# A change to a kernel

A Trainium2 kernel in Tile for eight cores. Each change is traced through the code before it is run; then its result is given, and at the end why.

## The inputs

From the reference program:

~~~python
D_MODEL = 1024
BATCH = 1
SEQ = 1024
DEPTH = 2
HEAD_DIM = 64
NORM_EPS = 1e-6
A_HEADS = 8
A_WIDTH = A_HEADS * HEAD_DIM
LORA_W = 64
LORA_A = 64
LNX_EPS = 64e-5
B_GROUPS = 8
B_GROUP_DIM = 64
B_WIDTH = B_GROUPS * B_GROUP_DIM
CHUNK = 128
GMLP_LN_EPS = 1e-5
EVEN_MIX = A_WIDTH + B_WIDTH
SHIFT_W = 3 * A_WIDTH + LORA_W + LORA_A
EVEN_IN = SHIFT_W + 2 * B_WIDTH + EVEN_MIX
C_HEADS = 16
C_KV_HEADS = 2
C_GROUP = C_HEADS // C_KV_HEADS
WINDOW = 128
ODD_MIX = C_HEADS * HEAD_DIM
KV_W = C_KV_HEADS * HEAD_DIM
ODD_IN = ODD_MIX + 2 * KV_W + ODD_MIX
N_EVEN = (DEPTH + 1) // 2
N_ODD = DEPTH // 2
kernel_name = "hybrid_rwkv7_gmlp_swa_adaln"
_drawn_inputs = setup_float32
def setup_float32(seed: int = 0) -> dict:
    key = jax.random.key(0)
    ks = jax.random.split(key, 32)
    f32 = jnp.float32
    nrm = lambda k, shape, s: (jax.random.normal(k, shape, f32) * s).astype(f32)
    D = D_MODEL
    return {
        "x": nrm(ks[0], (BATCH, SEQ, D), 1.0),
        "c": nrm(ks[1], (BATCH, D), 1.0),
        "ada_w": nrm(ks[2], (DEPTH, D, 3 * D), 0.2 * D ** -0.5),
        "ada_b": nrm(ks[3], (DEPTH, 3 * D), 0.1),
        "norm_g": 1.0 + nrm(ks[4], (DEPTH, D), 0.02),
        "e_w_in": nrm(ks[5], (N_EVEN, D, EVEN_IN), D ** -0.5),
        "e_mu": jax.random.uniform(ks[6], (N_EVEN, SHIFT_W), f32),
        "e_w0": -0.5 + nrm(ks[7], (N_EVEN, A_WIDTH), 0.5),
        "e_w_up": nrm(ks[8], (N_EVEN, LORA_W, A_WIDTH), 0.5 * LORA_W ** -0.5),
        "e_a0": nrm(ks[9], (N_EVEN, A_WIDTH), 0.5),
        "e_a_up": nrm(ks[10], (N_EVEN, LORA_A, A_WIDTH), 0.5 * LORA_A ** -0.5),
        "e_k_k": 0.85 + nrm(ks[11], (N_EVEN, A_WIDTH), 0.05),
        "e_k_a": 1.0 + nrm(ks[12], (N_EVEN, A_WIDTH), 0.05),
        "e_r_k": nrm(ks[13], (N_EVEN, A_HEADS, HEAD_DIM), 0.1),
        "e_lnx_g": 1.0 + nrm(ks[14], (N_EVEN, A_WIDTH), 0.02),
        "e_lnx_b": nrm(ks[15], (N_EVEN, A_WIDTH), 0.02),
        "e_sg_ln_g": 1.0 + nrm(ks[16], (N_EVEN, B_WIDTH), 0.02),
        "e_sg_ln_b": nrm(ks[17], (N_EVEN, B_WIDTH), 0.02),
        "e_sg_w": nrm(ks[18], (N_EVEN, B_GROUPS, CHUNK, CHUNK), CHUNK ** -0.5),
        "e_sg_b": 1.0 + nrm(ks[19], (N_EVEN, B_GROUPS, CHUNK), 0.02),
        "e_w_out": nrm(ks[20], (N_EVEN, EVEN_MIX, D), EVEN_MIX ** -0.5),
        "o_w_in": nrm(ks[21], (N_ODD, D, ODD_IN), D ** -0.5),
        "o_sinks": nrm(ks[22], (N_ODD, C_HEADS), 0.5),
        "o_w_out": nrm(ks[23], (N_ODD, ODD_MIX, D), ODD_MIX ** -0.5),
        "final_g": 1.0 + nrm(ks[24], (D,), 0.02),
    }
def setup_float32(seed=0):
    import zlib
    import numpy as np
    out = dict(_drawn_inputs(seed))
    spreads = {}
    factors = {'norm_g': 8.0,
     'e_w0': 28.672,
     'e_w_up': 64.0,
     'e_a0': 3.509,
     'e_a_up': 3.916,
     'e_k_k': 64.0,
     'e_k_a': 8.0,
     'e_r_k': 3.348,
     'e_lnx_g': 64.0,
     'e_lnx_b': 181.674,
     'e_sg_ln_g': 64.0,
     'e_sg_ln_b': 64.0,
     'e_sg_b': 64.0,
     'o_sinks': 200.0,
     'final_g': 22.121,
     'e_sg_w': 3.733,
     'o_w_in': 8.0,
     'o_w_out': 8.0}
    for name, (base, spread) in spreads.items():
        noise = np.random.default_rng([zlib.crc32(name.encode()), seed]).standard_normal(out[name].shape)
        drawn = base * np.exp(spread * noise) if base else spread * noise
        out[name] = __import__('jax').numpy.asarray(drawn.astype(out[name].dtype))
    for name, factor in factors.items():
        out[name] = (out[name] * factor).astype(out[name].dtype)
    return out
def setup_inputs():
    return {k: jnp.asarray(v).astype(jnp.bfloat16) for k, v in setup_float32(0).items()}
~~~

## The kernel

This version passes the check below. Parts that the changes do not touch are left out, as marked.

~~~python
import numpy as np
import ml_dtypes
import concourse.bass as bass
from concourse import mybir
BF = mybir.dt.bfloat16
F32 = mybir.dt.float32
FR = mybir.dt.float32r
I32 = mybir.dt.int32
ALU = mybir.AluOpType
ACTF = mybir.ActivationFunctionType
AX = mybir.AxisListType
ALL8 = ("core_a", "core_b", "hbm")
# ... lines 13 to 61 left out
def _alibi():
    slopes = (2.0 ** (-8.0 * np.arange(1, 17, dtype=np.float32) / 16)).astype(np.float64)
    rows = np.zeros((7, 16, 128), np.float64)
    def split(v):
        parts = []
        for _ in range(3):
# ... lines 68 to 72 left out
        rows[i] = h[:, None]
# ... lines 74 to 76 left out
    rows[6] = 1.0
# ... lines 78 to 81 left out
def kernel(tc, ins, outs):
    nc = tc.nc
    out = outs[0][0]
    G8 = [list(range(8))]
# ... lines 86 to 91 left out
    pid_v = nc.vector.partition_id()
    with tc.sbuf_pool(name="sb", bufs=1) as P, tc.sbuf_pool(name="wk", bufs=1) as W, tc.psum_pool(name="ps", bufs=6) as PS:
        def bank(dt=F32, n=512, parts=128):
            return PS.tile([parts, n], dt, name="pst", tag="pst", bufs=5)
        def pbank(n=512):
            return PS.tile([128, n], F32, name="psp", tag="psp", bufs=3)
        def V3(ap, a):
            return ap.rearrange("p (a b) -> p a b", a=a)
        def rsq(y, x, name, its=2):
            nc.vector.tensor_scalar(y.bitcast(I32), x.bitcast(I32), -0.5, 1597463007.0, ALU.mult, ALU.add)
            t = W.tile([128, int(np.prod(x.shape[1:]))], F32, name="nt" + name, tag="nt" + name)
            t = t[0:x.shape[0]]
            if len(x.shape) == 3:
                t = V3(t, x.shape[1])
            for _ in range(its):
                nc.vector.tensor_tensor(t, y, y, ALU.mult)
                nc.vector.scalar_tensor_tensor(t, t, -0.5, x, ALU.mult, ALU.mult)
                nc.vector.scalar_tensor_tensor(y, t, 1.5, y, ALU.add, ALU.mult)
# ... lines 110 to 129 left out
        ones = P.tile([128, 128], BF, name="ones")
        nc.vector.memset(ones[:], 1.0)
        ones32 = P.tile([128, 128], F32, name="ones32")
        nc.vector.memset(ones32[:], 1.0)
        onesr = P.tile([128, 128], FR, name="onesr")
        nc.vector.tensor_copy(onesr[:], ones[:])
        id32 = P.tile([128, 128], F32, name="id32")
        nc.vector.tensor_copy(id32[:], ident)
        mhalf = P.tile([128, 1], F32, name="mhalf")
        nc.gpsimd.memset(mhalf[:], -0.5)
        def pw(y, x):
            nc.gpsimd.tensor_tensor(y, x, mhalf[0:y.shape[0], :].to_broadcast(list(y.shape)), ALU.pow)
        wraw = P.tile([128, 8, 576], BF, name="wraw", tag="wraw")
        win = ins["e_w_in"][0]
        mu = ins["e_mu"]
        def wslice(c, src):
# ... lines 146 to 152 stand in the diff
            nc.gpsimd.dma_start(stage2[3 + i:4 + i, :].rearrange("p (a b) -> p a b", a=2), src.unsqueeze(1).to_broadcast([1, 2, 64]))
        rows = P.tile([1, 192], BF, name="rows")
        sgw = P.tile([128, 128], BF, name="sgw")
        vec = P.tile([128, 2, 64], BF, name="vec")
        def late_loads(after):
# ... lines 158 to 162 left out
            def w_(c, col0):
                wslice(c, win[:, bass.ds(pid * 64 + col0, 64)])
            w_(0, 512)
            xload(nc.sync, 4, 2)
            d(stage2[0:1, 0:64], mu[0:1, bass.ds(pid * 64 + 512, 64)])
            d(stage2[1:2, 0:64], mu[0:1, bass.ds(pid * 64, 64)])
            d(stage2[1:2, 64:128], mu[0:1, bass.ds(pid * 64 + 1024, 64)])
            d(stage2[0:1, 64:128], mu[0:1, 1600:1664])
            d(stage2[2:3, :], mu[0:1, 1536:1664])
            d(stage2[9:17, :], ins["final_g"][:].rearrange("(k p) -> k p", p=128))
# ... lines 173 to 179 stand in the diff
            w_(320, 2688)
            w_(384, 3200)
            d(rows[:, 64:192], ins["e_sg_b"][0])
            d(sgw[:], ins["e_sg_w"][0, 0])
            for i, n in enumerate(("e_sg_ln_g", "e_sg_ln_b")):
                d(vec[:, i, :], ins[n][0].partition_broadcast(128))
        def stage_cols(st, name, n):
            tp = bank(BF, 1024)
# ... lines 188 to 194 left out
        def mod(l, after_mm=lambda: None):
            mp = bank()
# ... lines 197 to 204 left out
            with tc.collective(replica_groups=G8, shared_outs=[modall[l][:]], sems=1) as cc:
                (r,) = cc.sems
                n = cc.remote_dma_broadcast_einops(modall[l][:], mine[:], remote_sem=r, repeat="R p f -> S p R f")
                cc.wait_inc(r, n, acquire=[modall[l][:]], expected_ns=1500)
                if l == 0:
                    late_loads(cc.last_trigger.ins)
        def mod_use(l):
            flat = modall[l][:].rearrange("p r m -> p (r m)")
            gs = P.tile([128, 8], F32, name="gs%d" % l)
            nc.vector.scalar_tensor_tensor(gs[:], flat[:, 8:16], 1.0, cols[:, 6 + 8 * l:14 + 8 * l], ALU.add, ALU.mult)
            return flat[:, 0:8], gs, flat[:, 16:24]
        ss = P.tile([128, 8], F32, name="ss")
        rst = P.tile([128, 8], F32, name="rst")
        xT = P.tile([128, 8, 1024], FR, name="xT", tag="xT")
# ... lines 219 to 278 left out
        def stage2_cols():
            tp = bank(BF, 1024)
# ... lines 281 to 287 left out
            nc.gpsimd.tensor_copy(aup[64:128, :], lup[64:128, :])
        C2ref = {}
        def C2(name, dt=F32, tag=None):
            C2ref[name] = P.tile([128, 512], dt, name=name, tag=tag or name)
# ... lines 292 to 298 stand in the diff
            s = slice(512 * hf, 512 * hf + 512)
            for k in range(ka, kb):
                w = wlow[:, k, c0 - 64:c0 - 64 + n] if lo else whi[:, k, c0:c0 + n]
                nc.tensor.matmul(ps[0:n, :], lhsT=w, rhs=xT[:, k, s], start=(k == 0 and not lo), stop=(k == 7 and last))
        def mixq(i, hf, ps):
            n = MT[i][1]
            q = W.tile([128, 513], F32, name="q", tag="q", bufs=2)
            nc.vector.tensor_tensor(q[0:n, 1:513], ps[0:n, :], rbc[0:n, 512 * hf:512 * hf + 512], ALU.mult)
            if hf == 0:
                nc.vector.tensor_scalar(q[0:n, 0:1], bt[0:n, i:i + 1], -1.0, None, ALU.mult)
                nc.vector.tensor_copy(qcar[0:n, i:i + 1], q[0:n, 512:513])
            else:
                nc.vector.tensor_copy(q[0:n, 0:1], qcar[0:n, i:i + 1])
            t1 = W.tile([128, 512], F32, name="t1", tag="t1", bufs=2)
            nc.scalar.activation(t1[0:n, :], q[0:n, 1:513], ACTF.Identity, scale=omu[0:n, i:i + 1], bias=bt[0:n, i:i + 1])
            return q, t1
        def mixin(i, hf, qt1):
# ... lines 316 to 320 left out
            if i == 0:
                mix(K2[r, :], 0, 64)
                mix(alo[64:128, s], 64, 128)
            elif i == 1:
                mix(R2[r, :], 0, 64)
                mix(V2[r, :], 64, 128)
# ... lines 327 to 341 stand in the diff
        def bc(ap64, n=4):
            return ap64.unsqueeze(1).to_broadcast([128, n, 64])
        def bcl(ap, w=64):
            return ap.unsqueeze(2).to_broadcast([128, ap.shape[1], w])
# ... lines 346 to 349 left out
        def decay():
            pin, pex = bank(), bank()
# ... lines 352 to 355 left out
            nc.scalar.activation(E1[:], pex[:], ACTF.Exp, scale=C1)
            nc.scalar.activation(E2[:], pin[:], ACTF.Exp, scale=-C1)
            dk.append(pin)
# ... lines 359 to 374 left out
        BKh = P.tile([128, 8, 128], BF, name="BKh", tag="BKh")
        Vt = P.tile([128, 8, 64], BF, name="Vt", tag="Vt")
        AR2 = P.tile([128, 2, 512], BF, name="AR2", tag="AR2")
        BK2 = P.tile([128, 2, 512], BF, name="BK2", tag="BK2")
        BH2 = P.tile([128, 2, 512], BF, name="BH2", tag="BH2")
# ... lines 380 to 383 left out
        WU = P.tile([128, 8, 128], BF, name="WU", tag="th")
# ... lines 385 to 389 left out
        def tok(dst, src, eng):
            pt = bank(BF, 1024)
            for jj in range(4):
# ... lines 393 to 401 stand in the diff
            n2 = W.tile([128, 8], F32, name="n2", tag="n2")
            n3 = W.tile([128, 8], F32, name="n3", tag="n3")
            nc.vector.tensor_scalar(n2[:], pn[:, 0:8], 1e-24, None, ALU.max)
            rsq(n3[:], n2[:], "k")
            n3b = W.tile([128, 8, 64], BF, name="n3b", tag="n3b")
            nc.vector.tensor_copy(n3b[:], bcl(n3[:]))
            return n3b
        def knorm2(n3b):
            pkk = bank()
            for jj in range(4):
                nc.tensor.matmul(pkk[:, 128 * jj:128 * jj + 128], lhsT=n3b[:, 2 * jj:2 * jj + 2, :], rhs=ident, start=True, stop=True)
# ... lines 413 to 415 left out
        kmod = C2("kmod")
        def prepA(pkk):
            nc.vector.scalar_tensor_tensor(kkn[:], K2[:], kcol[:, 0:1], pkk[:], ALU.mult, ALU.mult)
# ... lines 419 to 425 left out
        V2b = C2("V2b", BF)
        def prepR():
            nc.vector.tensor_tensor(AR2[:, 1, :], R2[:], E3[:], ALU.mult)
            nc.scalar.copy(V2b[:], V2[:])
        def bonus1():
            rkk = C2("rkk", F32, "s1")
            nc.vector.scalar_tensor_tensor(rkk[:], R2[:], rkc, kmod[:], ALU.mult, ALU.mult)
        same32 = P.tile([128, 128], F32, name="same32")
        def bonus2(pbn, i):
            nc.tensor.matmul(pbn[:, 128 * i:128 * i + 128], lhsT=same32[:], rhs=C2ref["rkk"][:, 128 * i:128 * i + 128], start=True, stop=True)
        def bonus3(pbn):
            nc.vector.tensor_tensor(ypre[:], pbn[:], V2[:], ALU.mult)
            nc.scalar.activation(ypre[:], ypre[:], ACTF.Identity, bias=lxb)
# ... lines 439 to 456 left out
        def matsB(hf, jj):
# ... lines 458 to 471 left out
        def levZ(hf, m):
            pz = bank()
# ... lines 474 to 479 left out
        def levX(hf, m, Z):
            h0 = 4 * hf
            h = slice(h0, h0 + 4)
            pxt = bank()
# ... lines 484 to 491 left out
        def postM(hf):
            h0 = 4 * hf
            pm = bank()
            for i in range(4):
                for p in range(2):
                    nc.tensor.matmul(pm[64 * p:64 * p + 64, 64 * i:64 * i + 64], lhsT=ch(PRD, h0 + i, p, 64, 128), rhs=ch(Vt, h0 + i, p), start=True, stop=True)
            nc.scalar.copy(AMV[:, h0:h0 + 4, 64:128], V3(pm[:, 0:256], 4))
# ... lines 499 to 506 left out
        def postG(hf):
# ... lines 508 to 527 left out
        def chstep(c):
# ... lines 529 to 534 left out
            if c % 8 == 0:
                ybank[c // 8] = bank()
            o = ybank[c // 8][64 * p:64 * p + 64, 64 * (j % 4):64 * (j % 4) + 64]
            nc.tensor.matmul(o, lhsT=ch(PRD, j, p, 0, 64), rhs=ch(WU, j, p, 64, 128), start=True, stop=False)
            nc.tensor.matmul(o, lhsT=ch(PRD, j, p, 128, 192), rhs=ch(Vt, j, p), start=False, stop=False)
            nc.tensor.matmul(o, lhsT=QT[rp, j, :], rhs=sb_, start=False, stop=True)
        def lnorm(src, n, eps, tag, res):
            sm = W.tile([128, n], F32, name="sm" + tag, tag="sm" + tag)
# ... lines 543 to 546 left out
            xc = W.tile([128, n, 64], F32, name="xc" + tag, tag="xc" + tag, bufs=2 if n == 4 else 1)
            nc.vector.tensor_tensor(xc[:], src, bcl(sm[:]), ALU.add)
            s2 = W.tile([128, n, 64], F32, name="s2" + tag, tag="s2" + tag)
            nc.scalar.activation(s2[:], xc[:], ACTF.Square)
            yield
            vr = W.tile([128, n], F32, name="vr" + tag, tag="vr" + tag)
# ... lines 553 to 560 stand in the diff
        gvT = P.tile([64, 1024], F32, name="gvT", tag="gvT")
        uT = P.tile([128, 1024], F32, name="uT", tag="uT")
        def puvz_mm(ps, i, hf, ka, kb):
            for k in range(ka, kb):
                nc.tensor.matmul(ps[:], lhsT=wuz[:, k, 128 * i:128 * i + 128], rhs=xT[:, k, 512 * hf:512 * hf + 512], start=(k == 0), stop=(k == 7))
        def puvz_ev(ps, i, hf):
            s = slice(512 * hf, 512 * hf + 512)
            if i == 0:
                zt = W.tile([128, 512], F32, name="zt", tag="zt")
                nc.vector.tensor_tensor(zt[:], ps[:], rbc[:, s], ALU.mult)
                tz = W.tile([128, 512], F32, name="tz", tag="tz")
                nc.scalar.activation(tz[:], zt[:], ACTF.Tanh, scale=0.5, bias=bth[:])
                nc.scalar.activation(zt[:], zt[:], ACTF.Identity, bias=bt[:, 3:4])
                nc.gpsimd.tensor_tensor(GG[:, s], tz[:], zt[:], ALU.mult)
                nc.gpsimd.tensor_tensor(GG[:, s], GG[:, s], zt[:], ALU.add)
            else:
                nc.vector.tensor_tensor(uT[:, s], ps[:], rbc[:, s], ALU.mult)
                nc.scalar.activation(gvT[:, s], uT[0:64, s], ACTF.Identity, bias=bt[0:64, 4:5])
        def uG():
            nc.scalar.activation(uT[64:128, :], uT[64:128, :], ACTF.Identity, bias=bt[64:128, 4:5])
            nc.gpsimd.tensor_tensor(uT[64:128, :], uT[64:128, :], GG[64:128, :], ALU.mult)
        gx = {}
        def gm1():
            pg = pbank()
            for j in range(8):
                nc.tensor.transpose(pg[:, 64 * j:64 * j + 64], gvT[:, 128 * j:128 * j + 128], id32[0:64, 0:64])
            gx["res"] = []
            gx["gen"] = lnorm(V3(pg[:], 8), 8, 1e-5, "b", gx["res"])
        def gm2():
            next(gx["gen"])
        def gm3():
            xc, vi = gx["res"][0]
            nc.gpsimd.tensor_tensor(xc[:], xc[:], bcl(vi[:]), ALU.mult)
            nc.gpsimd.tensor_tensor(xc[:], xc[:], bc(vec[:, 0, :], 8), ALU.mult)
            nc.gpsimd.tensor_tensor(xc[:], xc[:], bc(vec[:, 1, :], 8), ALU.add)
            xh = W.tile([128, 8, 64], BF, name="xh", tag="sq")
            xl = W.tile([128, 8, 64], BF, name="xl", tag="n3b")
            nc.scalar.copy(xh[:], xc[:])
            nc.gpsimd.tensor_tensor(xl[:], xc[:], xh[:], ALU.subtract)
            gx["x"] = (xh, xl)
        def gm4(hf):
            pm = pbank()
            for i in range(4):
# ... lines 604 to 606 left out
                nc.tensor.matmul(o, lhsT=ones[0:1, 0:64], rhs=rows[:, 64:192], start=False, stop=True)
            s = slice(512 * hf, 512 * hf + 512)
            pmS = W.tile([128, 512], F32, name="pmS", tag="t1", bufs=2)
# ... lines 610 to 616 stand in the diff
            nc.vector.tensor_tensor(YN[:], xc[:], bcl(vi[:]), ALU.mult)
            pt = bank(BF, 1024)
# ... lines 619 to 625 left out
            ya = W.tile([64, 512], F32, name="ya", tag="zt")
            nc.vector.tensor_tensor(ya[:], ypre[r, :], GG[0:64, s], ALU.mult)
            b = slice(4 * hf, 4 * hf + 4)
            nc.scalar.activation(yTa[0:64, b, :], V3(ya[:], 4), ACTF.Copy, scale=0.5)
            yield
            nc.vector.scalar_tensor_tensor(yTa[64:128, b, :], V3(ya[:], 4), 0.5, yTa[0:64, b, :], ALU.mult, ALU.subtract)
# ... lines 632 to 634 left out
        ada.append(P.tile([128, 8, 384], BF, name="ada1", tag="ada"))
# ... lines 636 to 638 left out
        ewoB = P.tile([128, 8, 1024], BF, name="ewoB", tag="xt")
        wx = P.tile([128, 2, 8, 1024], BF, name="wx", tag="xT")
        ewoA, owo = wx[:, 0], wx[:, 1]
        snk = P.tile([128, 16], BF, name="snk")
        def load_ewo(t, row0):
            src = ins["e_w_out"][0, row0:row0 + 512, :].rearrange("(r p) d -> p r d", p=64)
            for a in range(2):
                gate(t[64 * a:64 * a + 1, 0, 0:1])
                nc.sync.dma_start(t[64 * a:64 * a + 64, :, :], src)
# ... lines 648 to 651 left out
        yTa = P.tile([128, 8, 128], BF, name="yTa", tag="BK2")
        yTb = P.tile([128, 8, 128], BF, name="yTb", tag="AR2")
        x1T = P.tile([128, 8, 128], F32, name="x1T")
# ... lines 655 to 672 left out
        def sink_row():
            nc.vector.memset(nbt[:], 0.0)
            nc.vector.memset(nbt[:, 0:1], -1e30)
            nc.vector.tensor_copy(nb[:], nbt[:, bass.ds(pid_v, 1)].to_broadcast([1, 128]))
# ... lines 677 to 679 left out
        g1b = [P.tile([128, 512], F32, name="g1b%d" % b, tag=t) for b, t in enumerate(("K2", "R2"))]
        onb = {}
        OB = [128 * m for m in range(8)] + [1280 + 128 * m for m in range(8)] + [1024]
        def obias(i0, i1):
            for i in range(i0, i1):
                for k in range(8):
                    nc.tensor.matmul(onb["q"][:, 2 * i:2 * i + 2], lhsT=owi(k, OB[i], OB[i] + 128), rhs=sh3[:, k, :], start=(k == 0), stop=(k == 7))
        def obias_end():
            nc.vector.tensor_reduce(bq[:], onb["q"][:, 0:34].rearrange("p (a t) -> p a t", t=2), AX.X, ALU.add)
            nc.vector.tensor_scalar(bq[:, 0:8], bq[:, 0:8], 0.125, None, ALU.mult)
        def vbias():
            pbv = pbank()
            for k in range(8):
                for a in range(2):
# ... lines 694 to 704 stand in the diff
        h1T = P.tile([128, 8, 2, 128], BF, name="h1T", tag="rbc")
        kvm = P.tile([128, 384], BF, name="kvm")
        kva = P.tile([128, 8, 384], BF, name="kva", tag="wuz")
# ... lines 708 to 714 stand in the diff
        es = P.tile([128, 16], F32, name="es")
# ... lines 716 to 723 stand in the diff
        def split1(m):
            nc.scalar.activation(h1T[:, m, 0, :], x1T[:, m, :], ACTF.Copy, scale=gs1[:, m:m + 1])
            nc.scalar.activation(sqT[:, m, :], x1T[:, m, :], ACTF.Square)
            nc.vector.scalar_tensor_tensor(h1T[:, m, 1, :], x1T[:, m, :], gs1[:, m:m + 1], h1T[:, m, 0, :], ALU.mult, ALU.subtract)
        def small(m):
            for a in range(2):
                nc.tensor.matmul(pk[:, 0:128], lhsT=owi(m, 1024, 1152), rhs=h1T[:, m, a, :], start=(m == 0 and a == 0), stop=(m == 7 and a == 1))
            nc.tensor.matmul(pss[:, 0:2], lhsT=sqT[:, m, :], rhs=onesr[:, 0:2], start=(m == 0), stop=(m == 7))
            nc.tensor.matmul(pv[:, 0:128], lhsT=h1T[:, m, 0, :], rhs=owi(m, 1152, 1280), start=(m == 0), stop=(m == 7))
        def rstd(src, name):
# ... lines 734 to 736 left out
            pw(r[:], v[:])
# ... lines 738 to 743 left out
        def b4(ap):
            return ap.unsqueeze(1).to_broadcast([128, 4, 128])
        def qevac(b, pq):
            qt = W.tile([128, 4, 128], F32, name="qt", tag="q", bufs=2)
            nc.vector.tensor_tensor(qt[:], V3(pq[:], 4), b4(rsb8[:]), ALU.mult)
            nc.gpsimd.tensor_tensor(qt[:], qt[:], bcl(bq[:, 4 * b:4 * b + 4], 128), ALU.add)
            for e in range(2):
                dst, dlo, dhi = (t_[:, 8 * b:8 * b + 8, :].rearrange("p (a e) t -> p a e t", e=2)[:, :, e, :] for t_ in (qA[0:64], qS[0:64], qS[64:128]))
                s_ = qt[64 * e:64 * e + 64]
# ... lines 753 to 771 stand in the diff
            kvh = g // 2
            s_ = W.tile([128, 4, 128], F32, name="s_", tag="t1", bufs=2)
            hs = slice(4 * g, 4 * g + 4)
            for i2 in range(2):
                sp = bank()
# ... lines 777 to 781 left out
                s3 = V3(sp[:], 2)
                nc.scalar.copy(s_[:, 2 * i2:2 * i2 + 2, :], s3[:, :, 128:256])
# ... lines 784 to 789 left out
        def scoreB(g):
            (s_,) = st[g]
            pb = W.tile([128, 4, 128], BF, name="pb", tag="pb", bufs=2)
            for i in range(4):
                hd = 4 * g + i
                nc.scalar.activation(pb[:, i, :], s_[:, i, :], ACTF.Exp, bias=nmx[:, hd:hd + 1])
            hs = slice(4 * g, 4 * g + 4)
            nc.scalar.activation(es[:, hs], es[:, hs], ACTF.Exp)
            st[g] = pb
        def T_(g):
            pt = bank(BF, 1024)
            for i in range(4):
                nc.tensor.transpose(pt[:, 128 * i:128 * i + 128], st[g][:, i, :], ident)
            pPC = W.tile([128, 2, 4, 128], BF, name="pPC", tag="q", bufs=2)
            nc.scalar.copy(pPC[:, 1], V3(pt[:, 0:512], 4))
            nc.vector.tensor_tensor(pPC[:, 0], pPC[:, 1], b4(C("pmT")), ALU.mult)
            st[g] = pPC
        def PV(g):
# ... lines 808 to 816 left out
            yo = W.tile([128, 4, 64], BF, name="yo", tag="xca", bufs=2)
            nc.vector.tensor_tensor(yo[:], p65[:, :, 0:64], bcl(den[:, hs]), ALU.mult)
            st[g] = yo
        def Y(g):
            pyo = bank(BF, 1024)
            yof = st[g][:].rearrange("p a b -> p (a b)")
            for i in range(2):
                nc.tensor.transpose(pyo[:, 128 * i:128 * i + 128], yof[:, 128 * i:128 * i + 128], ident)
            yoT = W.tile([128, 2, 128], BF, name="yoT", tag="yoT", bufs=2)
            nc.vector.tensor_tensor(yoT[:], V3(pyo[:, 0:256], 2), GZ1[:, 2 * g:2 * g + 2, :], ALU.mult)
            st[g] = yoT
        def O(g):
            for b in range(2):
                for i in range(2):
# ... lines 831 to 837 stand in the diff
        def kcopies(b, src):
            for g in range(2):
                nc.vector.tensor_copy(kA[0:64, g, 128 * b:128 * b + 128], src[64 * g:64 * g + 64, 0:128])
# ... lines 841 to 846 stand in the diff
            nc.vector.tensor_copy(cols0[:], tp0[:, 0:8])
            sc = P.tile([128, 8], F32, name="sc")
            nc.scalar.activation(sc[:], cols0[:], ACTF.Tanh, scale=0.5)
            nc.vector.scalar_tensor_tensor(sc[:], sc[:], 1.0, cols0[:], ALU.add, ALU.mult)
            nc.vector.tensor_scalar(scb[:, :, 0], sc[:], 0.5, None, ALU.mult)
            nc.vector.scalar_tensor_tensor(scb[:, :, 1], sc[:], 0.5, scb[:, :, 0], ALU.mult, ALU.subtract)
            nc.gpsimd.memset(same32[:], 0.0)
# ... lines 854 to 859 stand in the diff
                nc.vector.tensor_copy(cols[:], tp[:, 0:22])
            mod(0, cols_)
# ... lines 862 to 867 left out
            shift0, gs0, gate0 = mod_use(0)
# ... lines 869 to 874 left out
            pbb = bank()
# ... lines 876 to 902 left out
            pmm(ps21, 2, 1, False)
            xnorm2(1)
            mixin(2, 0, m20)
            mixin(0, 0, m00)
            foldB(*fr)
            foldB(*fv)
            for k in range(8):
                nc.gpsimd.tensor_scalar(wuz[:, k, :], wraw[:, k, 320:576], gs0[:, k:k + 1], None, ALU.mult)
                if k == 3:
                    load_ewo(ewoB, 512)
            load_owi(2)
            ps01 = pbank()
            pmm(ps01, 0, 1, False, 0, 8, False)
            m21 = mixq(2, 1, ps21)
            mixin(2, 1, m21)
            pa = bank()
# ... lines 919 to 945 stand in the diff
            nc.tensor.transpose(gp[:, 0:128], sgw[:], ident)
            nc.vector.tensor_tensor(sgT[:], gp[:, 0:128], C("pcT"), ALU.mult)
# ... lines 948 to 951 left out
            pu = {}
            def pu_a(i, hf):
                pu[i, hf] = pbank()
                puvz_mm(pu[i, hf], i, hf, 0, 4)
            def pu_b(i, hf):
                puvz_mm(pu[i, hf], i, hf, 4, 8)
            def masks(m):
# ... lines 959 to 980 stand in the diff
                    if F:
                        F.pop(0)()
            for m in (2, 4, 8, 16, 32):
                Z = [levZ(0, m), levZ(1, m)]
                fill()
# ... lines 986 to 1074 stand in the diff
            small(7)
            rs1 = rstd(pss[:, 0:1], "rs1")
            dg1 = P.tile([128, 128], F32, name="dg1")
            nc.vector.tensor_scalar(dg1[:], id32[:], rs1[:, 0:1], None, ALU.mult)
            for m in (1, 2):
                qmat(m, pq[0])
            prs = bank()
            nc.tensor.matmul(prs[:, 0:128], lhsT=ones32[:], rhs=dg1[:], start=True, stop=True)
            rsb = P.tile([128, 128], F32, name="rsb")
            nc.scalar.copy(rsb[:], prs[:, 0:128])
            kt = P.tile([128, 128], F32, name="kt")
            nc.vector.tensor_tensor(kt[:], pk[:, 0:128], rsb[:], ALU.mult)
            nc.scalar.activation(kvm[:, 0:128], kt[:], ACTF.Identity, bias=bq[:, 16:17])
            nc.vector.scalar_tensor_tensor(kvm[:, 256:384], pv[:, 0:128], rs1[:, 0:1], bvb[:], ALU.mult, ALU.add)
            nc.vector.scalar_tensor_tensor(kvm[:, 128:256], kt[:], bq[:, 16:17], kvm[:, 0:128], ALU.add, ALU.subtract)
            with tc.collective(replica_groups=G8, shared_outs=[kva[:]], sems=1) as cc:
                (r,) = cc.sems
                n = cc.remote_dma_broadcast_einops(kva[:], kvm[:], remote_sem=r, repeat="R p f -> S p R f")
                cc.wait_inc(r, n, acquire=[kva[:]], expected_ns=2500)
            rsb8 = P.tile([128, 128], F32, name="rsb8")
            nc.vector.tensor_scalar(rsb8[:], rsb[:], 0.125, None, ALU.mult)
            kcopies(1, kvm)
            nc.vector.tensor_copy(V65[:, 1, :, 0:64], V3(kvm[:, 256:384], 2))
            qmat(3, pq[0])
            qevac(0, pq[0])
            for m in range(4, 8):
                qmat(m, pq[1])
# ... lines 1102 to 1137 stand in the diff
                s = slice(512 * b, 512 * b + 512)
                nc.vector.tensor_tensor(x2[:, s], px2[b][:], g1b[b][:], ALU.mult)
                nc.vector.tensor_tensor(x2[:, s], x2[:, s], x1k[:, s], ALU.add)
                nc.scalar.activation(sj[:, s], x2[:, s], ACTF.Square, accum_out=ss2[:, b:b + 1])
                nc.gpsimd.tensor_tensor(x2f[:, s], x2[:, s], fgb[:, s], ALU.mult)
# ... lines 1143 to 1146 left out
            nc.scalar.activation(of[:, 0:512], x2f[:, 0:512], ACTF.Copy, scale=rf[:, 0:1])
            nc.vector.tensor_scalar(of[:, 512:1024], x2f[:, 512:1024], rf[:, 0:1], None, ALU.mult)
            big = P.tile([128, 8, 1024], BF, name="big", tag="xt")
            with tc.collective(replica_groups=G8, shared_outs=[big[:]], sems=1) as cc:
                (r,) = cc.sems
                n = cc.remote_dma_broadcast_einops(big[:], of[:], remote_sem=r, repeat="R p f -> S p R f")
                cc.wait_inc(r, n, acquire=[big[:]], expected_ns=6000)
        nc.sync.dma_start(out.rearrange("(r p) f -> p r f", p=128), big[:])
~~~

## The check

Each version is built for the chip and then run in the instruction-level simulator with its race detector on. The run must end, and the outputs must be finite and agree with the reference within bounds. A version can fail by a data race, a semaphore race, a deadlock, NaN or inf, wrong values, a read of memory that it has not written, or a refusal by the build. The simulator fills memory that was never written with NaN and refuses most reads of bytes that still belong to an earlier tile. Tile gives a tile its slot at its first write; tiles of one tag take their slots in the order in which the code first writes them, while other ready work may be reordered; a deadlock over slots is found when the kernel is built.

## Change 1, to the kernel above

~~~diff
--- before.py
+++ after.py
@@ -146,7 +146,8 @@
             nc.sync.dma_start(wraw[:, :, c:c + src.shape[1]], src.rearrange("(k p) n -> p k n", p=128))
         wslice(192, win[:, 1536:1664])
         lup = P.tile([128, 64], BF, name="lup")
-        nc.gpsimd.dma_start(lup[0:64, :], ins["e_w_up"][0])
+        lupw = P.tile([65, 64], BF, name="lupw")
+        nc.gpsimd.dma_start(lupw[0:64, :], ins["e_w_up"][0])
         nc.gpsimd.dma_start(lup[64:128, :], ins["e_a_up"][0])
         for i, n in enumerate(("e_k_k", "e_k_a", "e_r_k", "e_lnx_g", "e_lnx_b", "e_a0")):
             src = ins[n][0] if n == "e_r_k" else ins[n][:, :]
@@ -173,7 +174,7 @@
             xload(nc.sync, 6, 2)
             w_(64, 0)
             w_(128, 1024)
-            d(rows[:, 0:64], ins["e_w0"][:, :])
+            d(lupw[64:65, :], ins["e_w0"][:, :])
             d(ct[:, 128:], cten[:, 128:])
             w_(448, 2176)
             w_(512, 1664)
@@ -292,7 +293,7 @@
             return C2ref[name]
         R2, K2, V2 = C2("R2"), C2("K2"), C2("V2")
         alo = P.tile([128, 1024], F32, name="alo", tag="c0")
-        lw = P.tile([64, 1024], BF, name="lw", tag="lw")
+        lw = P.tile([65, 1024], BF, name="lw", tag="lw")
         qcar = P.tile([128, 3], F32, name="qcar")
         def pmm(ps, i, hf, lo, ka=0, kb=8, last=True):
             c0, n = MT[i]
@@ -327,15 +328,14 @@
             else:
                 t3 = W.tile([64, 512], F32, name="t3", tag="zt")
                 mix(t3[:], 0, 64)
-                nc.scalar.activation(lw[:, s], t3[:], ACTF.Tanh)
+                nc.scalar.activation(lw[0:64, s], t3[:], ACTF.Tanh)
         sga = P.tile([128, 8, 64], BF, name="sga")
         th = C2("th")
         s1 = C2("s1")
         def decay_in():
             pwb = bank()
             for j in range(8):
-                nc.tensor.matmul(pwb[:, 64 * j:64 * j + 64], lhsT=lw[:, 128 * j:128 * j + 128], rhs=lup[0:64, :], start=True, stop=False)
-                nc.tensor.matmul(pwb[:, 64 * j:64 * j + 64], lhsT=ones[0:1, :], rhs=rows[:, 0:64], start=False, stop=True)
+                nc.tensor.matmul(pwb[:, 64 * j:64 * j + 64], lhsT=lw[:, 128 * j:128 * j + 128], rhs=lupw[:], start=True, stop=True)
             tw = W.tile([128, 512], F32, name="tw", tag="tz")
             nc.scalar.activation(tw[:], pwb[:], ACTF.Tanh, scale=0.5)
             nc.vector.tensor_scalar(sga[:].rearrange("p a b -> p (a b)"), tw[:], 1.0, None, ALU.add)
@@ -393,9 +393,11 @@
                 nc.tensor.transpose(pt[:, 128 * jj:128 * jj + 128], src[:, 128 * jj:128 * jj + 128], ident)
             d, s = dst.rearrange("p (h j) c -> p j h c", h=2), pt[:, 0:512].rearrange("p (j h c) -> p j h c", j=4, h=2)
             (nc.scalar.copy if eng is nc.scalar else eng.tensor_copy)(d, s)
-        def knorm1():
+        def ksq():
             sq = W.tile([128, 512], BF, name="sq", tag="sq")
             nc.scalar.activation(sq[:], K2[:], ACTF.Square, scale=kcol[:, 0:1])
+            return sq
+        def knorm1(sq):
             pn = bank()
             for jj in range(4):
                 nc.tensor.matmul(pn[:, 2 * jj:2 * jj + 2], lhsT=sq[:, 128 * jj:128 * jj + 128], rhs=C("ind"), start=True, stop=True)
@@ -553,8 +555,8 @@
             vi = W.tile([128, n], F32, name="vi" + tag, tag="vi" + tag)
             nc.vector.tensor_reduce(vr[:], s2[:], AX.X, ALU.add)
             yield
-            nc.vector.tensor_scalar(vr[:], vr[:], 1.0 / 64, eps, ALU.mult, ALU.add)
-            rsq(vi[:], vr[:], "l" + tag)
+            nc.gpsimd.tensor_scalar(vr[:], vr[:], 1.0 / 64, eps, ALU.mult, ALU.add)
+            pw(vi[:], vr[:])
             res.append((xc, vi))
             yield
         GG = P.tile([128, 1024], F32, name="GG", tag="c0")
@@ -610,7 +612,7 @@
             nc.scalar.activation(pmS[64:128, :], pm[64:128, :], ACTF.Copy, scale=0.5)
             nc.gpsimd.tensor_tensor(pmS[64:128, :], pmS[64:128, :], uT[64:128, s], ALU.mult)
             b = slice(4 * hf, 4 * hf + 4)
-            nc.scalar.copy(yTb[64:128, b, :], V3(pmS[64:128, :], 4))
+            nc.gpsimd.tensor_copy(yTb[64:128, b, :], V3(pmS[64:128, :], 4))
             nc.gpsimd.tensor_tensor(yTb[0:64, b, :], V3(pmS[64:128, :], 4), yTb[64:128, b, :], ALU.subtract)
         def finA(hf, xc, vi):
             YN = W.tile([128, 4, 64], BF, name="YN", tag="YN")
@@ -694,11 +696,12 @@
                     nc.tensor.matmul(pbv[:, 0:128], lhsT=sh3[:, k, a:a + 1].to_broadcast([128, 128]), rhs=owi(k, 1152, 1280), start=(k == 0 and a == 0), stop=(k == 7 and a == 1))
             nc.scalar.copy(bvb[:], pbv[:, 0:128])
         def gate_diag():
-            nc.gpsimd.tensor_tensor(dgg[:], id32[:].unsqueeze(1).to_broadcast([128, 8, 128]), bcl(gate1, 128), ALU.mult)
+            for b in range(2):
+                nc.gpsimd.tensor_tensor(dgg[b][:], id32[:].unsqueeze(1).to_broadcast([128, 4, 128]), bcl(gate1[:, 4 * b:4 * b + 4], 128), ALU.mult)
         def gate_row(b):
             pgb = pbank()
             for i in range(4):
-                nc.tensor.matmul(pgb[:, 128 * i:128 * i + 128], lhsT=onesr[:], rhs=dgg[:, 4 * b + i, :], start=True, stop=True)
+                nc.tensor.matmul(pgb[:, 128 * i:128 * i + 128], lhsT=onesr[:], rhs=dgg[b][:, i, :], start=True, stop=True)
             nc.scalar.activation(g1b[b][:], pgb[:], ACTF.Copy, scale=0.5)
         yAa = P.tile([128, 8, 128], BF, name="yAa", tag="kmod")
         yAb = P.tile([128, 8, 128], BF, name="yAb", tag="BH2")
@@ -708,7 +711,7 @@
         V65 = P.tile([128, 2, 2, 65], BF, name="V65")
         kvp = P.tile([128, 384], BF, name="kvp")
         qS = P.tile([128, 16, 128], BF, name="qS", tag="gvT")
-        dgg = P.tile([128, 8, 128], FR, name="dgg", tag="gvT")
+        dgg = [P.tile([128, 4, 128], FR, name="dgg%d" % b, tag=t) for b, t in enumerate(("th", "s1"))]
         sqT = P.tile([128, 8, 128], FR, name="sqT", tag="uT")
         mx = P.tile([128, 16], F32, name="mx")
         nmx = P.tile([128, 16], F32, name="nmx")
@@ -716,8 +719,8 @@
         den = P.tile([128, 16], F32, name="den")
         gtm = C("gt").bitcast(mybir.dt.uint16).unsqueeze(1).to_broadcast([128, 2, 128])
         sq_ = {}
-        def outproj(m, px, w, y):
-            o = px[:, 128 * (m % 4):128 * (m % 4) + 128]
+        def outproj(m, w, y):
+            o = pbank()[:, 0:128]
             for r_ in range(8):
                 nc.tensor.matmul(o, lhsT=w[:, r_, 128 * m:128 * m + 128], rhs=y[:, r_, :], start=(r_ == 0), stop=(r_ == 7))
             nc.vector.scalar_tensor_tensor(x1T[:, m, :], o, gate0[:, m:m + 1], x1T[:, m, :], ALU.mult, ALU.add)
@@ -753,19 +756,24 @@
                 nc.scalar.copy(dst, s_)
                 nc.vector.tensor_tensor(dlo, s_, dst, ALU.subtract)
                 nc.gpsimd.tensor_copy(dhi, dst)
+        zs = {}
         def zmat(b):
-            pz = bank()
+            pz = zs[b] = pbank()
             for i in range(4):
                 c = 1280 + 512 * b + 128 * i
                 for k in range(8):
                     nc.tensor.matmul(pz[:, 128 * i:128 * i + 128], lhsT=owi(k, c, c + 128), rhs=h1T[:, k, 0, :], start=(k == 0), stop=(k == 7))
-            return pz
-        def zevac(b, pz):
-            zb = W.tile([128, 4, 128], F32, name="zb", tag="zt")
-            nc.vector.tensor_tensor(zb[:], V3(pz[:], 4), b4(rsb[:]), ALU.mult)
+        def z1(b):
+            zb = W.tile([128, 4, 128], F32, name="zb", tag=("zt", "s2b")[b])
+            nc.vector.tensor_tensor(zb[:], V3(zs[b][:], 4), b4(rsb[:]), ALU.mult)
             nc.gpsimd.tensor_tensor(zb[:], zb[:], bcl(bq[:, 8 + 4 * b:12 + 4 * b], 128), ALU.add)
-            tz = W.tile([128, 4, 128], F32, name="tz1", tag="tz")
-            nc.scalar.activation(tz[:], zb[:], ACTF.Tanh, scale=0.5)
+            zs[b] = zb
+        def z2(b):
+            tz = W.tile([128, 4, 128], F32, name="tz1", tag=("tz", "xcb")[b])
+            nc.scalar.activation(tz[:], zs[b][:], ACTF.Tanh, scale=0.5)
+            zs[b] = (zs[b], tz)
+        def z3(b):
+            zb, tz = zs[b]
             nc.vector.scalar_tensor_tensor(GZ1[:, 4 * b:4 * b + 4, :], tz[:], 1.0, zb[:], ALU.add, ALU.mult)
         st = {}
         def scoreA(g):
@@ -831,7 +839,7 @@
                     k = 2 * g + i
                     nc.tensor.matmul(px2[b][:], lhsT=st[g][:, i, :], rhs=owo[:, k, 512 * b:512 * b + 512], start=(k == 0), stop=(k == 7))
         def x1tr(b):
-            pxt = bank()
+            pxt = pbank()
             for i in range(4):
                 nc.tensor.transpose(pxt[:, 128 * i:128 * i + 128], x1T[:, 4 * b + i, :], id32[:])
             nc.scalar.copy(x1k[:, 512 * b:512 * b + 512], pxt[:])
@@ -841,6 +849,7 @@
                 nc.vector.tensor_copy(kS[64:128, g, 128 * b:128 * b + 128], src[64 * g:64 * g + 64, 128:256])
                 nc.gpsimd.tensor_copy(kS[0:64, g, 128 * b:128 * b + 128], src[64 * g:64 * g + 64, 0:128])
         with tc.manual_schedule(engines={mybir.EngineType.PE, mybir.EngineType.Activation, mybir.EngineType.DVE, mybir.EngineType.Pool}):
+            sink_row()
             tp0 = bank(BF, 1024)
             nc.tensor.transpose(tp0[:, 0:8], stage0[0:8, :], ident[0:8, 0:8])
             cols0 = P.tile([128, 8], F32, name="cols0")
@@ -854,6 +863,7 @@
             nc.gpsimd.memset(same32[0:64, 0:64], 1.0)
             nc.gpsimd.memset(same32[64:128, 64:128], 1.0)
             nc.gpsimd.memset(Sb[:, 0, :], 0.0)
+            nc.gpsimd.memset(lw[64:65, :], 1.0)
             def cols_():
                 tp = bank(BF, 1024)
                 nc.tensor.transpose(tp[:, 0:22], stage[0:22, :], ident[0:22, 0:22])
@@ -919,27 +929,28 @@
             aproj_mm(pa, 0)
             pmm(ps01, 0, 1, True)
             bias(pbb, 1, (0, 128, 64, 192))
+            m01 = mixq(0, 1, ps01)
+            mixin(0, 1, m01)
             decay_in()
             ps10 = pbank()
-            pmm(ps10, 1, 0, False, 0, 8, False)
-            m01 = mixq(0, 1, ps01)
-            mixin(0, 1, m01)
+            pmm(ps10, 1, 0, False, 0, 4, False)
+            sq = ksq()
             decay()
-            n3b = knorm1()
+            n3b = knorm1(sq)
             aproj_mm(pa, 1)
             decay2()
             aproj_ev(pa)
             decay_pool()
-            pmm(ps10, 1, 0, True)
+            pmm(ps10, 1, 0, False, 4, 8, False)
             pkk = knorm2(n3b)
             prepA(pkk)
+            pmm(ps10, 1, 0, True)
+            nc.vector.tensor_tensor(kmod[:], s1[:], K2[:], ALU.mult)
             m10 = mixq(1, 0, ps10)
-            ps11 = pbank()
-            pmm(ps11, 1, 1, False, 0, 6, False)
-            nc.vector.tensor_tensor(kmod[:], s1[:], K2[:], ALU.mult)
             prepB()
             Ln = [matsA(0), matsA(1)]
-            pmm(ps11, 1, 1, False, 6, 8, False)
+            ps11 = pbank()
+            pmm(ps11, 1, 1, False, 0, 8, False)
             for hf in range(2):
                 levmask(Ln[hf], hf, 4)
             gp = bank(BF, 1024)
@@ -959,22 +970,30 @@
                 for hf in range(2):
                     levmask(Ln[hf], hf, m)
             lres, lg = {0: [], 1: []}, {}
+            mm_ = {}
             def rv1():
-                mx_ = mixq(1, 1, ps11)
-                mixin(1, 1, mx_)
-                prepR()
+                mm_[1] = mixq(1, 1, ps11)
+            def rv2():
+                mixin(1, 1, mm_[1])
                 load_owi(1)
+            def bon(i):
+                if i == 0:
+                    bonus1()
+                    mm_["b"] = pbank()
+                bonus2(mm_["b"], i)
+            def x1init():
+                nc.vector.tensor_copy(x1T[:], xT[:, :, bass.ds(pid_v * 128, 128)])
             F = [
                 lambda: (pmm(ps11, 1, 1, True, 0, 4), mixin(1, 0, m10)),
                 lambda: (pmm(ps11, 1, 1, True, 4, 8), masks(8)),
                 lambda: (tok(AMV[:, :, 0:64], AR2[:, 0, :], nc.scalar), rv1(), pu_a(1, 0)),
                 lambda: (pu_b(1, 0), tok(BKh[:, :, 0:64], BH2[:, 0, :], nc.scalar), masks(16)),
-                lambda: (matsB(0, 0), puvz_ev(pu[1, 0], 1, 0), pu_a(1, 1)),
-                lambda: (matsB(0, 1), pu_b(1, 1), masks(32)),
-                lambda: (tok(Vt[:], V2b[:], nc.scalar), matsB(1, 0), puvz_ev(pu[1, 1], 1, 1)),
-                lambda: (matsB(1, 1), tok(BKh[:, :, 64:128], BH2[:, 1, :], nc.scalar), mod(1)),
-                lambda: (postM(0), gm1(), gm2()),
-                lambda: (postM(1), gm2(), pu_a(0, 0)),
+                lambda: (rv2(), pu_a(1, 1)),
+                lambda: (prepR(), pu_b(1, 1), puvz_ev(pu[1, 0], 1, 0), masks(32)),
+                lambda: (tok(Vt[:], V2b[:], nc.scalar), matsB(0, 0), matsB(0, 1), puvz_ev(pu[1, 1], 1, 1)),
+                lambda: (matsB(1, 0), matsB(1, 1), gm1(), tok(BKh[:, :, 64:128], BH2[:, 1, :], nc.scalar)),
+                lambda: (postM(0), gm2(), mod(1), pu_a(0, 0)),
+                lambda: (postM(1), pu_b(0, 0), gm2()),
             ]
             def fill(n=1):
                 for _ in range(n):
@@ -986,89 +1005,91 @@
                 levX(0, m, Z[0])
                 levX(1, m, Z[1])
                 fill()
-            fill(9)
             postW(0)
-            pu_b(0, 0)
+            gm2()
+            puvz_ev(pu[0, 0], 0, 0)
             postW(1)
+            pu_a(0, 1)
+            postG(0)
             gm2()
-            postG(0)
-            puvz_ev(pu[0, 0], 0, 0)
+            bon(0)
+            bon(1)
+            postG(1)
             gm2()
+            pu_b(0, 1)
             chpre(0)
             def start_ln(hf):
                 lg[hf] = lnorm(V3(ybank[hf][:, 0:256], 4), 4, 64e-5, "a", lres[hf])
-            def load_xT():
-                nc.vector.tensor_copy(x1T[:], xT[:, :, bass.ds(pid_v * 128, 128)])
-                load_ewo(ewoA, 0)
             def sh3_():
                 nc.vector.tensor_copy(sh3[:, :, 0], shift1)
                 nc.vector.tensor_tensor(sh3[:, :, 1], shift1, sh3[:, :, 0], ALU.subtract)
             f0 = []
-            F += [lambda: (pu_a(0, 1), gm2()),
-                  lambda: (postG(1), gm3()),
-                  lambda: pu_b(0, 1),
-                  lambda: (puvz_ev(pu[0, 1], 0, 1), bonus1()),
-                  lambda: (pu.update(b=pbank()), bonus2(pu["b"], 0)),
-                  lambda: (bonus2(pu["b"], 1), uG()),
-                  lambda: bonus2(pu["b"], 2),
-                  lambda: (bonus2(pu["b"], 3), load_xT()),
-                  lambda: (bonus3(pu["b"]), start_ln(0), next(lg[0])),
-                  lambda: (gm4(0), next(lg[0])),
-                  lambda: next(lg[0]),
-                  lambda: (gm4(1), next(lg[0])),
-                  lambda: next(lg[0]),
-                  lambda: (f0.append(finA(0, *lres[0][0])), next(f0[0])),
-                  lambda: next(f0[0]),
-                  lambda: next(f0[0]),
+            N_ = lambda: None
+            lst = lambda: next(lg[0])
+            F += [lambda: gm3(),
+                  lambda: puvz_ev(pu[0, 1], 0, 1),
+                  lambda: bon(2),
+                  lambda: bon(3),
+                  lambda: bonus3(mm_["b"]),
+                  lambda: x1init(),
+                  lambda: sh3_(),
+                  lambda: uG(),
+                  lambda: (start_ln(0), lst()),
+                  lst, lst,
+                  N_, lst, lst,
+                  N_, N_,
                   ]
+            shift1, gs1, gate1 = mod_use(1)
             for c in range(16):
                 chstep(c)
                 if c < 14:
                     chpre(c + 1)
                 fill()
-            sink_row()
+            load_ewo(ewoA, 0)
             start_ln(1)
-            for _ in lg[1]:
+            next(lg[1])
+            next(lg[1])
+            gm4(0)
+            next(lg[1])
+            f0 = finA(0, *lres[0][0])
+            next(f0)
+            next(lg[1])
+            gm4(1)
+            next(lg[1])
+            next(f0)
+            next(f0)
+            onb["q"] = pbank()
+            obias(0, 8)
+            f1 = finA(1, *lres[1][0])
+            next(f1)
+            next(f0)
+            for _ in f1:
                 pass
-            for _ in f0[0]:
-                pass
+            obias(8, 17)
+            vbias()
             late_small()
+            with tc.collective(replica_groups=G8, shared_outs=[yAa[:]], sems=1) as cc:
+                (r,) = cc.sems
+                n = cc.remote_dma_broadcast_einops(yAa[:], yTa[:], remote_sem=r, rearrange="R p S f -> S p R f")
+                cc.wait_inc(r, n, acquire=[yAa[:]], expected_ns=2500)
             with tc.collective(replica_groups=G8, shared_outs=[yAb[:]], sems=1) as cc:
                 (r,) = cc.sems
                 n = cc.remote_dma_broadcast_einops(yAb[:], yTb[:], remote_sem=r, rearrange="R p S f -> S p R f")
                 cc.wait_inc(r, n, acquire=[yAb[:]], expected_ns=2500)
             gate(owo[0:1, 0, 0:1])
             nc.sync.dma_start(owo, ins["o_w_out"][0].rearrange("(k p) d -> p k d", p=128))
-            shift1, gs1, gate1 = mod_use(1)
-            sh3_()
-            f1 = finA(1, *lres[1][0])
-            next(f1)
-            onb["q"] = pbank()
-            obias(0, 8)
-            for _ in f1:
-                pass
-            with tc.collective(replica_groups=G8, shared_outs=[yAa[:]], sems=1) as cc:
-                (r,) = cc.sems
-                n = cc.remote_dma_broadcast_einops(yAa[:], yTa[:], remote_sem=r, rearrange="R p S f -> S p R f")
-                cc.wait_inc(r, n, acquire=[yAa[:]], expected_ns=2500)
             gate_diag()
-            px = [pbank(), pbank()]
+            obias_end()
             for m in range(8):
-                outproj(m, px[m // 4], ewoB, yAb)
-            obias(8, 17)
-            obias_end()
-            vbias()
-            gate_row(0)
-            gate_row(1)
-            nc.gpsimd.memset(V65[:, 1], 1.0)
-            nc.gpsimd.memset(V65[:, 0], 0.0)
+                outproj(m, ewoA, yAa)
             pk, pv, pss = bank(), bank(), bank()
-            px = [pbank(), pbank()]
             for m in range(8):
-                outproj(m, px[m // 4], ewoA, yAa)
+                outproj(m, ewoB, yAb)
                 split1(m)
                 if m > 1:
                     small(m - 2)
+            nc.gpsimd.memset(V65[:, 1], 1.0)
+            nc.gpsimd.memset(V65[:, 0], 0.0)
             small(6)
             pq = [bank(), bank()]
             qmat(0, pq[0])
@@ -1102,36 +1123,48 @@
             nc.vector.tensor_copy(kvp[:], kva[:, bass.ds((pid_v + 7) % 8, 1), :].rearrange("p a b -> p (a b)"))
             kcopies(0, kvp)
             nc.vector.tensor_tensor(V65[:, 0, :, 0:64], V3(kvp[:, 256:384], 2), V3(kvm[:, 256:384], 2), ALU.subtract)
+            GZ1 = P.tile([128, 8, 128], F32, name="GZ1", tag="c0")
+            px2 = [pbank(), pbank()]
+            x1k = P.tile([128, 1024], F32, name="x1k", tag="uT")
+            scoreA(0)
             qevac(1, pq[1])
-            GZ1 = P.tile([128, 8, 128], F32, name="GZ1", tag="c0")
-            pz0 = zmat(0)
-            scoreA(0)
+            zmat(0)
+            z1(0)
             scoreB(0)
-            zevac(0, pz0)
             scoreA(1)
-            px2 = [pbank(), pbank()]
-            x1k = P.tile([128, 1024], F32, name="x1k", tag="gvT")
-            for g in range(4):
-                T_(g)
-                if g < 3:
-                    scoreB(g + 1)
-                if g < 2:
-                    scoreA(g + 2)
-                if g == 0:
-                    pz1 = zmat(1)
-                if g:
-                    Y(g - 1)
-                PV(g)
-                if g:
-                    O(g - 1)
-                if g == 0:
-                    zevac(1, pz1)
-                if g >= 2:
-                    x1tr(g - 2)
+            z2(0)
+            T_(0)
+            scoreB(1)
+            zmat(1)
+            z1(1)
+            scoreA(2)
+            z3(0)
+            PV(0)
+            T_(1)
+            scoreB(2)
+            z2(1)
+            scoreA(3)
+            Y(0)
+            PV(1)
+            T_(2)
+            scoreB(3)
+            z3(1)
+            O(0)
+            x1tr(0)
+            Y(1)
+            PV(2)
+            T_(3)
+            O(1)
+            x1tr(1)
+            gate_row(0)
+            Y(2)
+            PV(3)
+            O(2)
+            gate_row(1)
             Y(3)
             O(3)
             ss2 = P.tile([128, 2], F32, name="ss2")
-            x2 = P.tile([128, 1024], F32, name="x2", tag="uT")
+            x2 = P.tile([128, 1024], F32, name="x2", tag="gvT")
             x2f = P.tile([128, 1024], F32, name="x2f", tag="rbc")
             sj = W.tile([128, 1024], BF, name="sj", tag="t1", bufs=2)
             for b in range(2):
~~~

### Trace

1. Hunks in order.
 - `lupw` [65,64] takes `e_w_up` in rows 0–63 and `e_w0` in row 64. `lw` grows to 65 rows, and the `ones`×`rows` matmul goes.
 - `knorm1` is split into `ksq` and `knorm1(sq)`, tag "sq".
 - `lnorm` ends on Pool with `pw`. `yTb[64:128]` is copied on Pool.
 - `dgg` becomes two tiles on tags "th" and "s1".
 - `outproj` takes a `pbank()` per m. `zmat` uses pbank, and `zevac` becomes `z1`/`z2`/`z3` with tags zt/s2b and tz/xcb. `x1tr` uses pbank.
 - `sink_row` moves first, and a memset of `lw[64:65]` is added.
 - The order of the mix, decay and prep code changes, with a new F list, a new chain list and a new tail.
 - Attention is unrolled, and `x1k` and `x2` exchange tags uT and gvT.

2. Are all 65 rows of `lw` and `lupw` written before `decay_in`? `nc.gpsimd.memset(lw[64:65, :], 1.0)` stands in the opening section. `activation(lw[0:64, s], ...)` comes from mixin(2,0) and mixin(2,1), both before `decay_in`. `lupw[0:64]` comes from the gpsimd DMA and `d(lupw[64:65, :], ins["e_w0"][:, :])` from `late_loads`, called in mod(0). The source shape is what `rows[:, 0:64]` took, [1,64]. K=65 from partition 0 is at most 128, bf16 on both sides, and each 64-column group is one start/stop matmul. The constant row times w0 replaces the second matmul exactly. `rows[:, 64:192]` keeps its writer, and `aup` still reads `lup[64:128]`.

3. Does `ksq` see all of K2? It follows `mixin(0, 1, m01)`, which now precedes `decay_in`, so both halves are written. ps10: k 0–3 (start at 0), k 4–7, then the lo pass with stop at 7, then `mixq`. ps11: hi k 0–7, then lo 0–4 and 4–8 in fills 1 and 2, then `rv1` in fill 3. `qcar[:,1]` is written by m10 before rv1 reads it.

4. Generator counts. `lnorm` shows three yields, with lines 543–546 hidden. The earlier code calls gm2 five times before gm3, so five yields are known to exist. New gm2 calls: fill 9, fill 10, after postW(0), after postG(0), after postG(1): five. lg[0]: one with start_ln, two `lst`, then two more: five by c=13. lg[1]: 2+1+1+1 = five. `lres` is appended in the fifth segment, before each finA.

5. `finA` gets four plain `next(f0)`. The earlier code shows three and then a `for`. One yield is printed; lines 619–625 and 632–634 are left out. Four yields are needed, or the last call raises. The printed lines neither confirm nor refute that, so it remains a risk and not a finding.

6. Fills: two per m over five values of m give ten, and the new F has ten entries, so dropping `fill(9)` loses nothing. masks(8) is in fill 2, before m=8's Z (after four fills); masks(16) is in fill 4, before six; masks(32) is in fill 6, before eight. prepR is fill 6, after rv2 in fill 5; matsB(0,·) and tok(Vt) are 7; matsB(1,·) is 8; postM(0) is 9; postM(1) is 10. gm1 in fill 8 needs gvT's second half, written in fill 7. Producers lead everywhere.

7. PSUM tag psp, three slots. pu(1,0) is freed by puvz_ev in fill 6, pu(1,1) in fill 7. pg (fill 8) is read at latest by the third gm2. With pu(0,0) that makes two, then pu(0,1) and the bonus bank. All readers precede the next writers in program order. Tail: pm, pm, onb, pbv; pm(0) is read inside gm4(0). onb is released by `obias_end` before the first `outproj`, and each of the sixteen outproj banks is read by its own DVE instruction. In attention, zs[0] and zs[1] are read by z1 before O(0). px2 is first written in O(0), so it holds two slots from there; x1tr(0), x1tr(1), gate_row(0) and gate_row(1) share the third, each copied off by ScalarE at once. No cycle.

8. Tag pst, five slots: pk, pv, pss, pq0, prs and then pq1, as before. `scoreA(0)` now precedes `qevac(1, pq[1])`, so pq[1] is held while two score banks come. The others were read by rstd, the copy to rsb, the kvm lines and qevac(0). scoreA(0) and scoreA(1) need only heads 0–7, written by qevac(0); scoreA(2) follows qevac(1).

9. Attention state. For g=0: A,B,T,PV,Y,O; the same order holds for g=1, 2 and 3. z3(0) precedes Y(0) and Y(1) (GZ1 rows 0–3), and z3(1) precedes Y(2). s_ uses two slots of "t1": A2's slot was freed by B0. pb: T0 precedes B2. "q": PV(0) precedes T(2). zb1 on s2b and tz1 on xcb are 2048 bytes, like the tiles that held them, whose last readers are the lnorm reduce and gm3.

10. Shared tags. "th": WU is last read in chstep. "s1": rkk is last read in bon(3). gate_diag follows both, and each `dgg` half is 2048 bytes, as those tiles are. gvT: gvT, qS, x2, with qS last read in scoreA(3). uT: uT, sqT, x1k, with sqT last read in small(7). c0: GG is last read in finA, before z3(0). K2 and R2 are read last well before gate_row. xT: x1init and pu_b read it before `load_ewo(ewoA, 0)`. Tiles in lines 655–672 cannot be seen.

11. lg[1] against f0 on the single "via" slot: vi1 is first written in lg[1]'s fifth step, and `next(f0)` reads vi0 into YN before the fourth. The two xca slots hold xc0 and xc1. Closed without a cycle.

12. Pool operands: `pw` reads SBUF vr and mhalf, and the yTb copy reads SBUF pmS; no PSUM. The Trainium skill's GPSIMD page warns that consecutive Pool instructions do not order the cores against each other, and the subtract reads what the copy wrote; Tile tracks that RAW pair and places the semaphore.

13. `mod_use(1)` before the chain puts gs1 on DVE behind the mod(1) collective. Its sends need fill-9 work only, so every core posts them without gs1; a stall, not a hang. `sh3_` runs inside the loop, after shift1 is bound, and before obias. `sink_row`'s printed lines use memsets and pid_v only. late_small now comes after obias and vbias; its body is not printed.

14. Weighing: no printed line gives a race, a slot cycle or an unwritten read. The riskiest new access is the 65th row of `lw`, closed by the memset of `lw[64:65, :]` before any matmul. Doubt stays on finA's hidden yields and hidden tag owners. The forecast is a pass.

Verdict before the run: it passes the check (chance of passing: 77 in 100).

### Result

The version passed the check.

## Why change 1 passed

A near version read memory that it had not written, or went out of bounds:

~~~text
concourse.bass_interp.WorkerFailure: Worker process crashed during simulation: 1 (exit code 1), 2 (exit code 1), 3 (exit code 1), 4 (exit code 1), 5 (exit code 1), 6 (exit code 1), 7 (exit code 1), 8 (exit code 1)
Worker 1 raised RuntimeError: Attempt to read data for sbuf tensor nb_221 (id: 99) accessed memory that's uninitialized
(The other workers' errors are in this exception's `raised`, and on stderr.)
~~~

From that version to this one:

~~~diff
--- before.py
+++ after.py
@@ -850,4 +850,5 @@
                 nc.gpsimd.tensor_copy(kS[0:64, g, 128 * b:128 * b + 128], src[64 * g:64 * g + 64, 0:128])
         with tc.manual_schedule(engines={mybir.EngineType.PE, mybir.EngineType.Activation, mybir.EngineType.DVE, mybir.EngineType.Pool}):
+            sink_row()
             tp0 = bank(BF, 1024)
             nc.tensor.transpose(tp0[:, 0:8], stage0[0:8, :], ident[0:8, 0:8])
@@ -1079,5 +1080,4 @@
             nc.sync.dma_start(owo, ins["o_w_out"][0].rearrange("(k p) d -> p k d", p=128))
             gate_diag()
-            sink_row()
             obias_end()
             for m in range(8):
~~~

The place where it could most easily have broken is the bias row `nb`. Its printed writer is `nc.vector.tensor_copy(nb[:], nbt[:, bass.ds(pid_v, 1)].to_broadcast([1, 128]))` inside `sink_row`, after the two memsets of `nbt`. The kernel before the change called `sink_row()` right after the chain loop, ahead of `late_small()`.

The near version instead called it after `gate_diag()`, hence after `late_small()`. Its run stopped with "Attempt to read data for sbuf tensor nb_221 (id: 99) accessed memory that's uninitialized", so some read of `nb` was traced before that writer. The message does not name the reader. `late_small` is the likely one: it stood after `sink_row()` in the earlier kernel and before it in the near version. Its body is left out.

The passing version makes `sink_row()` the first call under `tc.manual_schedule`, so the write stands ahead of every later call in that block, whichever of them reads `nb`. Its printed lines use only `nbt`, which they fill by memset, and `pid_v`, so they need nothing computed later.

The rule comes from the check, as the message confirms: a version can fail by a read of memory that it has not written. Tile can order a reader only behind a write the code has already issued.

On a chip. No chip run of this version is shown, and a pass in the simulator leaves that open.

The trace in hindsight. Steps 2 to 4 and 6 closed real risks from printed lines; recounts agree: ten fills, five `gm2` calls, five steps for each of lg[0] and lg[1].

Step 13 met the decisive move but closed it only on what `sink_row` reads ("use memsets and pid_v only"). It did not ask who reads `nb`, and noted the shifted `late_small` without linking the two. Step 14 ranked the 65th row of `lw` as riskiest, where the near run failed on `nb`.

The pass settles step 5's doubt: `finA` allows four plain `next(f0)`. It also settles the hidden tag owners of step 10 as far as this run goes. Step 10's last read of qS in scoreA(3) and step 13's sends of mod(1) rested on left-out lines.

To carry over. When a change moves a setup helper such as `sink_row`, list the tiles it writes and place it before every call that may read them, including helpers whose bodies are elsewhere, such as `late_small`.
